# A change to a kernel

A Trainium2 kernel in Tile. Each change is traced through the code before it is run; then its result is given, and at the end why.

## The inputs

From the reference program:

~~~python
D_MODEL = 2048
BATCH = 1
SEQ = 512
DEPTH = 2
EXPAND = 2
D_INNER = EXPAND * D_MODEL
CONV_K = 4
EPS = 1e-6
LRU_WIDTH = D_INNER // 2
LRU_BLOCKS = 16
LRU_BLOCK = LRU_WIDTH // LRU_BLOCKS
LRU_C = 8.0
MLSTM_WIDTH = D_INNER - LRU_WIDTH
MLSTM_HEADS = 4
MLSTM_DV = MLSTM_WIDTH // MLSTM_HEADS
MLSTM_DQK = MLSTM_DV // 2
MLSTM_CHUNK = 64
MLSTM_GATE_IN = MLSTM_HEADS * (2 * MLSTM_DQK + MLSTM_DV)
EVEN_IN = LRU_WIDTH + MLSTM_WIDTH + D_INNER
SSD_HEADDIM = 64
SSD_HEADS = D_INNER // SSD_HEADDIM
SSD_GROUPS = 8
SSD_HPG = SSD_HEADS // SSD_GROUPS
SSD_STATE = 128
SSD_CHUNK = 128
SSD_CONV_DIM = D_INNER + 2 * SSD_GROUPS * SSD_STATE
SSD_IN = D_INNER + SSD_CONV_DIM + SSD_HEADS
N_EVEN = (DEPTH + 1) // 2
N_ODD = DEPTH // 2
kernel_name = "hybrid_rglru_mlstm_ssd_trunk"
~~~

The reference program's inputs, by name, type and shape:

~~~text
x: float32 [1, 512, 2048]
e_norm: float32 [1, 2048]
e_w_in: float32 [1, 2048, 8192]
e_conv_l_w: float32 [1, 4, 2048]
e_conv_l_b: float32 [1, 2048]
e_lru_wa: float32 [1, 16, 128, 128]
e_lru_ba: float32 [1, 2048]
e_lru_wx: float32 [1, 16, 128, 128]
e_lru_bx: float32 [1, 2048]
e_lru_lam: float32 [1, 2048]
e_conv_m_w: float32 [1, 4, 2048]
e_conv_m_b: float32 [1, 2048]
e_w_q: float32 [1, 4, 512, 256]
e_w_k: float32 [1, 4, 512, 256]
e_w_v: float32 [1, 4, 512, 512]
e_w_o: float32 [1, 4, 512, 512]
e_w_if: float32 [1, 4096, 8]
e_b_if: float32 [1, 8]
e_m_norm: float32 [1, 4, 512]
e_w_out: float32 [1, 4096, 2048]
o_norm: float32 [1, 2048]
o_w_in: float32 [1, 2048, 10304]
o_conv_w: float32 [1, 4, 6144]
o_conv_b: float32 [1, 6144]
o_dt_bias: float32 [1, 64]
o_a_log: float32 [1, 64]
o_d_skip: float32 [1, 64]
o_gnorm: float32 [1, 4096]
o_w_out: float32 [1, 4096, 2048]
final_norm: float32 [2048]
~~~

## The kernel

This version passes the check below.

~~~python
from contextlib import ExitStack
import numpy as np
import concourse.bass as bass
import concourse.tile as tile
from concourse import mybir
from concourse._compat import with_exitstack
F32 = mybir.dt.float32
F32R = mybir.dt.float32r
AF = mybir.ActivationFunctionType
ALU = mybir.AluOpType
PSUM = bass.MemoryType.PSUM
DRAM = bass.MemoryType.DRAM
P = 128
S = 512
D = 2048
KD = D // P
EPS = 1e-6
NH = 4
NG = 8
_W = [
    ("e_norm", 16),
    ("ident", 128), ("mask", 128), ("gsel", 36), ("o_norm", 16), ("f_norm", 16),
    ("cl_w", 64), ("cl_b", 16), ("ba", 16), ("bx", 16), ("lam", 16),
    ("cm_w", 64), ("cm_b", 16), ("m_norm", 16), ("b_i", 1), ("b_f", 1),
    ("oc_w", 192), ("oc_b", 48), ("dskip", 32), ("gnorm", 32),
    ("dt_b", 1), ("a_log", 1),
]
OFF = {}
_o = 0
for _n, _c in _W:
    OFF[_n] = (_o, _c)
    _o += _c
NPAR = _o
LAG = dict(P=6, rs=2, late=3, dtr=15, CB=5, xtr=4, st=3, yo=1, att_rs=3, vtr=2, aitr=12, num=4, pr=3)
QS = [(5, 10)] * (NG - 1) + [(3, 6)]
@with_exitstack
def trunk(ctx, tc, x_t, par, w_in0, w_qkvo, w_lru, w_if, w_out0, w_in1, w_out1, out):
    nc = tc.nc
    v, sc, gp, pe = nc.vector, nc.scalar, nc.gpsimd, nc.tensor
    MUL, ADD, SUB, MAX, MIN = ALU.mult, ALU.add, ALU.subtract, ALU.max, ALU.min
    cst = ctx.enter_context(tc.tile_pool(name="cst", bufs=1))
    wp = ctx.enter_context(tc.tile_pool(name="wp", bufs=3))
    pmm = ctx.enter_context(tc.tile_pool(name="pmm", bufs=3, space=PSUM))
    pax = ctx.enter_context(tc.tile_pool(name="pax", bufs=4, space=PSUM))
    pon = ctx.enter_context(tc.tile_pool(name="pon", bufs=1, space=PSUM))
    dr = ctx.enter_context(tc.tile_pool(name="dr", bufs=1, space=DRAM))
    def dma(o, i):
        return nc.sync.dma_start(o, i)
    prm = cst.tile([P, NPAR], F32, name="prm")
    def pc(name, j=0, n=1):
        o = OFF[name][0] + j
        return prm[:, o:o + n]
    ident = pc("ident", 0, 128)
    mask = pc("mask", 0, 128)
    eps = cst.tile([P, 1], F32, name="eps")
    v.memset(eps, EPS)
    ones_r = cst.tile([P, P], F32R, name="ones_r")
    ones = ones_r.bitcast(F32)
    r_bc = cst.tile([P, S], F32, name="r_bc")
    acc_t = cst.tile([P, KD, S], F32, name="acc")
    acc = [acc_t[:, k] for k in range(KD)]
    xh = [cst.tile([P, S], F32R, name=f"xh{k}") for k in range(KD)]
    xl = [cst.tile([P, S], F32R, name=f"xl{k}") for k in range(KD)]
    xpairs = list(zip(xh, xl))
    raws = [cst.tile([P, S + 3], F32, name=f"raw{i}") for i in range(2)]
    for t in raws:
        v.memset(t[:, 0:3], 0.0)
    raw_i = [0]
    def next_raw():
        raw_i[0] += 1
        return raws[raw_i[0] % len(raws)]
    gens = []
    def spawn(g):
        gens.append([0, g])
        step(gens[-1])
    def step(e):
        try:
            e[0] = next(e[1])
        except StopIteration:
            gens.remove(e)
    def tick():
        for e in list(gens):
            e[0] -= 1
            if e[0] <= 0:
                step(e)
    def drain():
        while gens:
            tick()
    def load_w(src, n=512, dst=None):
        with tc.high_priority(offset=3000):
            raw = wp.tile([P, 512], F32, tag="wraw", name="wraw")
            if dst is None:
                hi = wp.tile([P, 512], F32R, tag="whi", name="whi", bufs=4)
                lo = wp.tile([P, 512], F32R, tag="wlo", name="wlo", bufs=4)
            else:
                hi, lo = dst
            nc.sync.dma_start(raw[:, :n], src)
            sc.copy(hi[:, :n], raw[:, :n])
            v.tensor_tensor(lo[:, :n], raw[:, :n], hi[:, :n].bitcast(F32), op=SUB)
        return hi, lo
    def mm3(ps, w, mov, first, last):
        (wh, wl), (mh, ml) = w, mov
        pe.matmul(ps, wh, mh, start=first, stop=False)
        pe.matmul(ps, wh, ml, start=False, stop=False)
        pe.matmul(ps, wl, mh, start=False, stop=last)
    def proj(ps, chunks, mov):
        n = len(mov)
        i = 0
        for c, src in enumerate(chunks):
            hi, lo = load_w(src)
            for kk in range(4):
                ks = slice(kk * P, (kk + 1) * P)
                mm3(ps, (hi[:, ks], lo[:, ks]), mov[i], i == 0, i == n - 1)
                i += 1
            if c < len(chunks) - 1:
                tick()
    def split(hi, lo, src):
        sc.copy(hi, src)
        v.tensor_tensor(lo, src, hi.bitcast(F32), op=SUB)
    def mmt(name="mm"):
        return pmm.tile([P, S], F32, tag="mm", name=name)
    def axt(name="ax"):
        return pax.tile([P, S], F32, tag="ax", name=name)
    def recip(dst, src, w=S):
        for o in range(0, w, P):
            v.reciprocal(dst[:, o:o + P], src[:, o:o + P])
    def rstd(dst, ssq, n):
        hi, lo = st("rh", F32R), st("rl", F32R)
        split(hi, lo, ssq)
        yield LAG["rs"]
        ps = axt("rs")
        pe.matmul(ps, ones_r, hi, start=True, stop=False)
        pe.matmul(ps, ones_r, lo, start=False, stop=True)
        tmp = st("std")
        sc.activation(tmp, ps, AF.Sqrt, bias=eps, scale=1.0 / n)
        recip(dst, tmp)
    def log1p(dst, e, t1, t2):
        v.tensor_scalar(t1, e, 2.0, None, op0=ADD)
        v.reciprocal(t1, t1)
        v.tensor_tensor(t1, e, t1, op=MUL)
        v.tensor_tensor(t2, t1, t1, op=MUL)
        v.tensor_scalar(dst, t2, 1.0 / 15, 1.0 / 13, op0=MUL, op1=ADD)
        for c in (11, 9, 7, 5, 3, 1):
            v.tensor_tensor(dst, dst, t2, op=MUL)
            v.tensor_scalar(dst, dst, 1.0 / c, None, op0=ADD)
        v.scalar_tensor_tensor(dst, t1, 2.0, dst, op0=MUL, op1=MUL)
    def softplus(dst, x, s, t0, t1, t2):
        v.scalar_tensor_tensor(t0, x, -1.0, x, op0=MUL, op1=MAX)
        sc.activation(t0, t0, AF.Exp, scale=-1.0)
        log1p(dst, t0, t1, t2)
        v.tensor_scalar(t0, x, s, 0.0, op0=MUL, op1=MAX)
        v.tensor_tensor(dst, dst, t0, op=ADD)
    def evac(o, a, b, op):
        with tc.high_priority(offset=1000):
            v.tensor_tensor(o, a, b, op=op)
    def conv(dst, raw, w, b):
        sc.activation(dst, raw[:, 3:3 + S], AF.Identity, bias=b, scale=w[:, 3:4])
        for i in range(3):
            v.scalar_tensor_tensor(dst, raw[:, i:i + S], w[:, i:i + 1], dst, op0=MUL, op1=ADD)
    def prenorm(k, norm):
        sc.mul(xh[k], acc[k], pc(norm, k))
        v.scalar_tensor_tensor(xl[k], acc[k], pc(norm, k), xh[k].bitcast(F32), op0=MUL, op1=SUB)
    def sumsq(src, first, ssq, sq, eng=gp):
        if first:
            sc.activation(ssq, src, AF.Square)
        else:
            sc.activation(sq, src, AF.Square)
            eng.tensor_tensor(ssq, ssq, sq, op=ADD)
    def outproj(w_out, g, ys, js, done=None):
        for j in js:
            ps = mmt("po")
            proj(ps, [w_out[j, g]], ys)
            evac(acc[j], acc[j], ps, ADD)
            if done is not None:
                done(j)
            tick()
    def cols(w, j):
        return [w[j, c] for c in range(4)]
    qd = [dr.tile([2, P, S], F32, name=f"qd{h}") for h in range(NH)]
    kd = [dr.tile([2, P, S], F32, name=f"kd{h}") for h in range(NH)]
    vd = [dr.tile([P, 4, S], F32, name=f"vd{h}") for h in range(NH)]
    od = [dr.tile([4, P, S], F32, name=f"od{h}") for h in range(NH)]
    md = dr.tile([2 * NH, S], F32, name="md")
    pL0 = tc.tile_pool(name="L0", bufs=1)
    L0 = pL0.__enter__()
    sp = [L0, 7]
    def st(name="s", dt=F32):
        return sp[0].tile([P, S], dt, tag="s", name=name, bufs=sp[1])
    nlam = L0.tile([P, 16], F32, name="nlam")
    aiT = L0.tile([P, 16], F32, name="aiT")
    ln = [L0.tile([P, 16], F32, name=f"ln{i}") for i in range(3)]
    n0 = OFF["ident"][0]
    dma(prm[:, :n0], par[:, :n0])
    dma(acc_t[:, 0:1], x_t[:, 0:1])
    dma(acc_t[:, 1:2], x_t[:, 1:2])
    for k in range(2, KD, 2):
        dma(acc_t[:, k:k + 2], x_t[:, k:k + 2])
        if k == 4:
            dma(prm[:, n0:], par[:, n0:])
    for k in range(KD):
        prenorm(k, "e_norm")
    v.tensor_scalar(ones_r, mask, 0.0, 1.0, op0=MUL, op1=ADD)
    ssq0 = [st("ssq0"), st("ssq0b")]
    for k in range(KD):
        sumsq(acc[k], k < 2, ssq0[k % 2], None if k < 2 else st("sq"), gp if k % 2 else v)
    def yslot(name):
        return (L0.tile([P, S], F32R, tag="yh", name=name + "h", bufs=8),
                L0.tile([P, S], F32R, tag="yl", name=name + "l", bufs=8))
    pA = tc.tile_pool(name="A", bufs=1)
    PA = pA.__enter__()
    wif = PA.tile([P, 32, 8], F32, name="wif")
    dma(wif, w_if)
    ps_g = pon.tile([P, S], F32, tag="on", name="ps_g")
    v.memset(ps_g, 0.0)
    gcount = [0]
    def gate_mm(kt, rhs):
        for i in range(4):
            pe.matmul(ps_g[32 * i:32 * i + 8, :], wif[:, kt[i]], rhs[i],
                      start=(gcount[0] == 0), stop=(gcount[0] == 7), tile_position=(0, 32 * i))
        gcount[0] += 1
    for h in range(NH):
        xm, xc = [], []
        for t in range(4):
            j = 4 * h + t
            ps = mmt("xm")
            proj(ps, cols(w_in0, 16 + j), xpairs)
            if j == 0:
                v.tensor_tensor(ssq0[0], ssq0[0], ssq0[1], op=ADD)
                spawn(rstd(r_bc, ssq0[0], D))
                drain()
            raw = next_raw()
            evac(raw[:, 3:], ps, r_bc, MUL)
            m = yslot("xm")
            split(m[0], m[1], raw[:, 3:])
            xm.append(m)
            a = st("ca")
            conv(a, raw, pc("cm_w", 4 * j, 4), pc("cm_b", j))
            s = st("cs")
            sc.activation(s, a, AF.Sigmoid)
            v.tensor_tensor(a, a, s, op=MUL)
            c = yslot("xc")
            split(c[0], c[1], a)
            xc.append(c)
            tick()
            if j == 0:
                softplus(nlam, pc("lam", 0, 16), -1.0, *ln)
                v.tensor_scalar(nlam, nlam, -8.0, None, op0=MUL)
        zm = []
        for t in range(4):
            j = 4 * h + t
            ps = mmt("zm")
            proj(ps, cols(w_in0, 48 + j), xpairs)
            z = PA.tile([P, S], F32, tag="zm", name="zm", bufs=4)
            evac(z, ps, r_bc, MUL)
            s = st("zs")
            sc.activation(s, z, AF.Sigmoid)
            v.scalar_tensor_tensor(z, z, pc("m_norm", j), s, op0=MUL, op1=MUL)
            zm.append(z)
            tick()
        def vgen(vt, h, t):
            yield LAG["vtr"]
            pt = axt("vtr")
            for s in range(4):
                pe.transpose(pt[:, s * P:(s + 1) * P], vt[:, s * P:(s + 1) * P], ident)
            vn = PA.tile([P, 4, P], F32, tag="vn", name="vn", bufs=2)
            sc.copy(vn.rearrange("p a b -> p (a b)"), pt)
            dma(vd[h][:, :, t * P:(t + 1) * P], vn)
        def ggen(kt, rhs):
            yield 2
            gate_mm(kt, rhs)
        vts = []
        for t in range(4):
            ps = mmt("v")
            proj(ps, [w_qkvo[h, 4 + t]], xm)
            vt = PA.tile([P, S], F32, tag="vt", name="vt", bufs=5)
            sc.copy(vt, ps)
            vts.append(vt)
            spawn(vgen(vt, h, t))
            tick()
        spawn(ggen([16 + 4 * h + t for t in range(4)], vts))
        for t in range(4):
            ps = mmt("o")
            proj(ps, [w_qkvo[h, 8 + t]], xm)
            s = st("os")
            sc.activation(s, ps, AF.Sigmoid)
            v.tensor_tensor(zm[t], zm[t], s, op=MUL)
            dma(od[h][t], zm[t])
            tick()
        qk = []
        for t in range(4):
            ps = mmt("qk")
            proj(ps, [w_qkvo[h, t]], xc)
            q = PA.tile([P, S], F32, tag="qk", name="qk", bufs=4)
            if t < 2:
                sc.copy(q, ps)
                dma(qd[h][t], q)
            else:
                sc.activation(q, ps, AF.Copy, scale=1.0 / 16)
                dma(kd[h][t - 2], q)
            qk.append(q)
            tick()
        spawn(ggen([2 * h, 2 * h + 1, 8 + 2 * h, 9 + 2 * h], qk))
    def gates():
        g_s = st("gs")
        sc.copy(g_s, ps_g)
        yield 1
        pg = axt("pg")
        pe.matmul(pg[0:36], pc("gsel", 0, 36), g_s, start=True, stop=True)
        g_i, g_f, g_t0, g_t1, g_t2 = [st(f"g{i}")[0:4] for i in range(5)]
        g_G = st("gG")[0:4]
        v.tensor_scalar(g_i, pg[0:4], pc("b_i")[0:4], None, op0=ADD)
        sc.copy(g_f, pg[32:36])
        v.tensor_scalar(g_f, g_f, pc("b_f")[0:4], None, op0=ADD)
        softplus(g_G, g_f, -1.0, g_t0, g_t1, g_t2)
        for c in range(4):
            cs = slice(c * P, (c + 1) * P)
            v.tensor_tensor_scan(g_t0[:, cs], ones[0:4], g_G[:, cs],
                                 0.0 if c == 0 else g_t0[:, c * P - 1:c * P], op0=MUL, op1=ADD)
        v.tensor_tensor(g_i, g_i, g_t0, op=ADD)
        v.tensor_tensor_scan(g_t1, g_i, g_i, 0.0, op0=MAX, op1=MAX)
        v.tensor_tensor(g_t2, g_t0, g_t1, op=SUB)
        sc.activation(g_t2, g_t2, AF.Exp)
        dma(md[0:NH], g_t1)
        dma(md[NH:2 * NH], g_t2)
        yield LAG["aitr"]
        pt = axt("aitr")
        for s in range(4):
            pe.transpose(pt[:, 4 * s:4 * s + 4], g_i[:, s * P:(s + 1) * P], ident[0:4, 0:4])
        sc.copy(aiT, pt[:, 0:16])
    def lru_tile(j, out_y):
        ps = mmt("xl")
        proj(ps, cols(w_in0, j), xpairs)
        raw = next_raw()
        evac(raw[:, 3:], ps, r_bc, MUL)
        xc = PB.tile([P, S], F32, tag="xc", name="xc", bufs=2)
        conv(xc, raw, pc("cl_w", 4 * j, 4), pc("cl_b", j))
        ch = PB.tile([P, S], F32R, tag="ch", name="ch", bufs=1)
        cl = PB.tile([P, S], F32R, tag="cl", name="cl", bufs=1)
        split(ch, cl, xc)
        tick()
        psz = mmt("zl")
        proj(psz, cols(w_in0, 32 + j), xpairs)
        z = PB.tile([P, S], F32, tag="z", name="z", bufs=1)
        evac(z, psz, r_bc, MUL)
        spawn(lru_gates(j, xc, ch, cl, z, out_y))
        tick()
    def lru_gates(j, xc, ch, cl, z, out_y):
        yield LAG["pr"]
        wh, wl = load_w(w_lru[j], 256)
        pr, pi = axt("pr"), axt("pi")
        for b, pg in ((0, pr), (1, pi)):
            ws = slice(b * P, (b + 1) * P)
            mm3(pg, (wh[:, ws], wl[:, ws]), (ch, cl), True, True)
        r = st("r")
        i = st("i")
        s = st("zs")
        sc.activation(r, pr, AF.Sigmoid, bias=pc("ba", j))
        sc.activation(i, pi, AF.Sigmoid, bias=pc("bx", j))
        sc.activation(s, z, AF.Sigmoid)
        v.tensor_tensor(z, z, s, op=MUL)
        v.tensor_tensor(i, i, xc, op=MUL)
        v.tensor_scalar(r, r, nlam[:, j:j + 1], None, op0=MUL)
        a = st("a")
        sc.activation(a, r, AF.Exp)
        sc.activation(r, r, AF.Tanh, scale=-1.0)
        a2 = st("a2")
        sc.activation(a2, a, AF.Square)
        v.scalar_tensor_tensor(r, a2, 1.0, r, op0=ADD, op1=MUL)
        sc.activation(r, r, AF.Sqrt)
        v.tensor_tensor(i, i, r, op=MUL)
        v.tensor_tensor_scan(r, a, i, 0.0, op0=MUL, op1=ADD)
        v.tensor_tensor(r, r, z, op=MUL)
        y = yslot("yl")
        split(y[0], y[1], r)
        out_y.append(y)
    def attention(h, out_y):
        def at(name):
            return PB.tile([P, S], F32, tag="at", name=name, bufs=6)
        q = [at("q") for _ in range(2)]
        k = [at("k") for _ in range(2)]
        for t in range(2):
            dma(q[t], qd[h][t])
            dma(k[t], kd[h][t])
        M, em = at("M"), at("em")
        dma(M, md[h].partition_broadcast(P))
        dma(em, md[NH + h].partition_broadcast(P))
        yield LAG["P"]
        pt = []
        for j in range(4):
            n = S - j * P
            p = PB.tile([P, n], F32, tag=f"P{j}", name="Pt", bufs=1)
            v.tensor_scalar(p, M[:, j * P:], aiT[:, 4 * j + h:4 * j + h + 1], 0.0, op0=SUB, op1=MAX)
            sc.activation(p, p, AF.Exp, scale=-1.0)
            gp.tensor_tensor(p[:, :P], p[:, :P], mask, op=MUL)
            pt.append(p)
        yield 1
        for j in range(4):
            n = S - j * P
            ps = axt("S")
            for t in range(2):
                pe.matmul(ps[:, :n], k[t][:, j * P:(j + 1) * P], q[t][:, j * P:],
                          start=(t == 0), stop=(t == 1))
            v.tensor_tensor(pt[j], pt[j], ps[:, :n], op=MUL)
            if j == 1:
                yield 1
        psum = st("psum")
        sc.copy(psum, pt[0])
        for j in range(1, 4):
            gp.tensor_tensor(psum[:, j * P:], psum[:, j * P:], pt[j], op=ADD)
        yield LAG["num"]
        hs = []
        for t in range(4):
            pn = axt("num")
            V = PB.tile([P, 4, P], F32, tag="V", name="V", bufs=2)
            dma(V, vd[h][:, :, t * P:(t + 1) * P])
            for j in range(4):
                pe.matmul(pn[:, j * P:], V[:, j], pt[j], start=(j == 0), stop=(j == 3))
            if t == 0:
                pd = axt("den")
                pe.matmul(pd, ones, psum, start=True, stop=True)
                ad = st("ad")
                sc.activation(ad, pd, AF.Abs)
                v.tensor_tensor(em, em, ad, op=MAX)
                recip(em, em)
                ssq = st("ssq")
            hh = at("h")
            v.tensor_tensor(hh, pn, em, op=MUL)
            hs.append(hh)
            sumsq(hh, t == 0, ssq, None if t == 0 else st("sq"))
            yield 1
        yield LAG["att_rs"]
        yield from rstd(ssq, ssq, S)
        for t in range(4):
            og = PB.tile([P, S], F32, tag="og", name="og", bufs=1)
            dma(og, od[h][t])
            v.tensor_tensor(og, og, ssq, op=MUL)
            v.tensor_tensor(hs[t], hs[t], og, op=MUL)
            y = yslot("ym")
            split(y[0], y[1], hs[t])
            out_y.append(y)
    drain()
    pA.__exit__(None, None, None)
    pB = tc.tile_pool(name="B", bufs=1)
    PB = pB.__enter__()
    spawn(gates())
    for g in range(4):
        yl, ym = [], []
        for t in range(4):
            lru_tile(4 * g + t, yl)
            if t == 0:
                spawn(attention(g, ym))
        while len(ym) < 4:
            tick()
        ssq1 = st("ssq1") if g == 3 else None
        def last(j):
            prenorm(j, "o_norm")
            sumsq(acc[j], j == 0, ssq1, None if j == 0 else st("sq"))
        outproj(w_out0, 4 + g, ym, range(KD))
        assert len(yl) == 4
        outproj(w_out0, g, yl, range(KD), done=last if g == 3 else None)
    dad = dr.tile([64, S], F32, name="dad")
    ed = dr.tile([64, S], F32, name="ed")
    dcd = dr.tile([64, 2], F32, name="dcd")
    ps = mmt("dt")
    proj(ps, cols(w_in1, 80), xpairs)
    spawn(rstd(r_bc, ssq1, D))
    drain()
    pB.__exit__(None, None, None)
    pL0.__exit__(None, None, None)
    L1 = ctx.enter_context(tc.tile_pool(name="L1", bufs=1))
    sp[0], sp[1] = L1, 6
    def lt(tag, bufs=1, shape=(P, S), dt=F32):
        return L1.tile(list(shape), dt, tag=tag, name=tag, bufs=bufs)
    dasT, dtT, dwT = [lt(n, shape=(P, 4, 64)) for n in ("dasT", "dtT", "dwT")]
    dcb = lt("dcb", shape=(P, 64, 2))
    na = lt("na", shape=(P, 1))[0:64]
    dc = lt("dc", shape=(P, 2))[0:64]
    def dtgen():
        d0 = st("d0")[0:64]
        dt = st("dt")[0:64]
        t0, t1, t2 = st("t0")[0:64], st("t1")[0:64], st("t2")[0:64]
        v.tensor_tensor(d0, ps[0:64], r_bc[0:64], op=MUL)
        v.tensor_scalar(d0, d0, pc("dt_b")[0:64], None, op0=ADD)
        softplus(dt, d0, 1.0, t0, t1, t2)
        sc.activation(na, pc("a_log")[0:64], AF.Exp)
        v.tensor_scalar(na, na, -1.0, None, op0=MUL)
        v.tensor_scalar(t0, dt, na, None, op0=MUL)
        for c in range(4):
            cs = slice(c * P, (c + 1) * P)
            v.tensor_tensor_scan(d0[:, cs], ones[0:64], t0[:, cs], 0.0, op0=MUL, op1=ADD)
            sc.activation(t1[:, cs], d0[:, cs], AF.Exp, scale=-1.0, bias=d0[:, (c + 1) * P - 1:(c + 1) * P])
        dma(dad, d0)
        sc.activation(t2, d0, AF.Exp)
        dma(ed, t2)
        v.tensor_copy(dc, t2.rearrange("p (c l) -> p c l", l=P)[:, 1:3, P - 1])
        dma(dcd, dc)
        dma(dcb.rearrange("p a b -> p (a b)"), dcd.rearrange("a b -> (a b)").partition_broadcast(P))
        v.tensor_tensor(t1, t1, dt, op=MUL)
        yield LAG["dtr"]
        for src, dst in ((d0, dasT), (dt, dtT), (t1, dwT)):
            pt = axt("dtr")
            for c in range(4):
                pe.transpose(pt[:, c * 64:(c + 1) * 64], src[:, c * P:(c + 1) * P], ident[0:64, 0:64])
            sc.copy(dst.rearrange("p a b -> p (a b)"), pt[:, 0:256])
    def yslot1(name):
        return lt("yh", 6, dt=F32R), lt("yl", 6, dt=F32R)
    def xbc(j, dst):
        ps = mmt("xbc")
        proj(ps, cols(w_in1, 32 + j), xpairs)
        raw = next_raw()
        evac(raw[:, 3:], ps, r_bc, MUL)
        conv(dst, raw, pc("oc_w", 4 * j, 4), pc("oc_b", j))
        s = st("xs")
        sc.activation(s, dst, AF.Sigmoid)
        v.tensor_tensor(dst, dst, s, op=MUL)
    def bcgen(G):
        Bt, Ct = G["Bt"], G["Ct"]
        CB, Bn = lt("CB", shape=(P, 4, P)), lt("Bn", shape=(P, 3 * P))
        G["CB"], G["Bn"] = CB, Bn
        yield LAG["CB"]
        ps = axt("CB")
        for c in range(4):
            cs = slice(c * P, (c + 1) * P)
            pe.matmul(ps[:, cs], Bt[:, cs], Ct[:, cs], start=True, stop=True)
        v.tensor_tensor(CB, ps.rearrange("p (c l) -> p c l", l=P),
                        mask.unsqueeze(1).to_broadcast([P, 4, P]), op=MUL)
        ps = axt("Btr")
        for c in range(3):
            cs = slice(c * P, (c + 1) * P)
            pe.transpose(ps[:, cs], Bt[:, cs], ident)
        sc.copy(Bn, ps[:, :3 * P])
    def pair(G, t, xs):
        Ct, CB, Bn = G["Ct"], G["CB"], G["Bn"]
        j = 4 * G["g"] + t
        h0 = 2 * j
        pts = []
        dabs = []
        for e in range(2):
            dab = lt("dab", 2)
            dma(dab, dad[h0 + e].partition_broadcast(P))
            dabs.append(dab)
        E = lt("E", 1)
        dma(E[0:64], ed[h0].partition_broadcast(64))
        dma(E[64:128], ed[h0 + 1].partition_broadcast(64))
        yield LAG["xtr"]
        ps = axt("xtr")
        for c in range(4):
            cs = slice(c * P, (c + 1) * P)
            pe.transpose(ps[:, cs], xs[:, cs], ident)
        p4 = ps.rearrange("p (c h d) -> p c h d", h=2, d=64)
        xdt = lt("xdt", 2, (P, 4, P))
        xw = lt("xw", 2, (P, 3, P))
        v.tensor_tensor(xw.rearrange("p c (h d) -> p c h d", d=64), p4[:, 0:3],
                        dwT[:, 0:3, h0:h0 + 2].unsqueeze(3).to_broadcast([P, 3, 2, 64]), op=MUL)
        v.tensor_tensor(xdt.rearrange("p c (h d) -> p c h d", d=64), p4,
                        dtT[:, :, h0:h0 + 2].unsqueeze(3).to_broadcast([P, 4, 2, 64]), op=MUL)
        for e in range(2):
            pt = lt("Pt", 2, (P, 4, P))
            for c in range(4):
                v.tensor_scalar(pt[:, c], dabs[e][:, c * P:(c + 1) * P], dasT[:, c, h0 + e:h0 + e + 1], 0.0,
                                op0=SUB, op1=MIN)
            sc.activation(pt, pt, AF.Exp)
            v.tensor_tensor(pt, pt, CB, op=MUL)
            pts.append(pt)
        yield LAG["st"]
        pst = axt("st")
        for c in range(3):
            cs = slice(c * P, (c + 1) * P)
            pe.matmul(pst[:, cs], Bn[:, cs], xw[:, c], start=True, stop=True)
        Sx = lt("Sx", 1, (P, 3, P))
        sc.copy(Sx[:, 0], pst[:, 0:P])
        for c in (1, 2):
            v.tensor_tensor(Sx[:, c].rearrange("p (h d) -> p h d", d=64),
                            Sx[:, c - 1].rearrange("p (h d) -> p h d", d=64),
                            dcb[:, h0:h0 + 2, c - 1].unsqueeze(2).to_broadcast([P, 2, 64]), op=MUL)
            v.tensor_tensor(Sx[:, c], Sx[:, c], pst[:, c * P:(c + 1) * P], op=ADD)
        pd = axt("yd")
        for c in range(4):
            for e in range(2):
                pe.matmul(pd[e * 64:(e + 1) * 64, c * P:(c + 1) * P], xdt[:, c, e * 64:(e + 1) * 64],
                          pts[e][:, c], start=True, stop=True)
        v.scalar_tensor_tensor(xs, xs, pc("dskip", j), pd, op0=MUL, op1=ADD)
        yield LAG["yo"]
        po = axt("yo")
        for c in range(1, 4):
            cs = slice(c * P, (c + 1) * P)
            pe.matmul(po[:, cs], Sx[:, c - 1], Ct[:, cs], start=True, stop=True)
        v.tensor_tensor(E[:, P:], E[:, P:], po[:, P:], op=MUL)
        v.tensor_tensor(xs[:, P:], xs[:, P:], E[:, P:], op=ADD)
        G["y"][t] = xs
    def ztile(G, t):
        j = 4 * G["g"] + t
        ps = mmt("z")
        proj(ps, cols(w_in1, j), xpairs)
        z = lt("z", 1)
        evac(z, ps, r_bc, MUL)
        s = st("zs")
        sc.activation(s, z, AF.Sigmoid)
        v.tensor_tensor(z, z, s, op=MUL)
        def fin():
            while G["y"][t] is None:
                yield 1
            y = G["y"][t]
            v.tensor_tensor(y, y, z, op=MUL)
            if t == 0:
                G["ssq"] = lt("ssq")
            sumsq(y, t == 0, G["ssq"], None if t == 0 else st("sq"))
            G["n"] += 1
        spawn(fin())
    def late(G):
        while G["n"] < 4:
            yield 1
        yield LAG["late"] if G["g"] < NG - 1 else 1
        ssq = G["ssq"]
        yield from rstd(ssq, ssq, S)
        for t in range(4):
            y = G["y"][t]
            v.scalar_tensor_tensor(y, y, pc("gnorm", 4 * G["g"] + t), ssq, op0=MUL, op1=MUL)
            if G["g"] == NG - 1 and t >= 2:
                p = xpairs[KD - 4 + t]
            else:
                p = yslot1("y")
            split(p[0], p[1], y)
            G["out"].append(p)
    spawn(dtgen())
    prev = None
    for g in range(NG):
        G = dict(g=g, y=[None] * 4, n=0, out=[])
        G["Bt"], G["Ct"] = lt("Bt"), lt("Ct")
        xbc(32 + g, G["Bt"])
        tick()
        xbc(40 + g, G["Ct"])
        spawn(bcgen(G))
        tick()
        def q(lo, hi):
            if prev is not None and hi > lo:
                assert len(prev["out"]) == 4
                outproj(w_out1, prev["g"], prev["out"], range(lo, hi))
        for t in range(4):
            xs = lt("xs", 5)
            xbc(4 * g + t, xs)
            spawn(pair(G, t, xs))
            tick()
            if t == 1:
                q(0, QS[g][0])
        for t in range(4):
            ztile(G, t)
            tick()
            if t == 1:
                q(*QS[g])
        spawn(late(G))
        q(QS[g][1], KD)
        prev = G
    drain()
    wl = [load_w(w_out1[j, NG - 1], dst=xpairs[j] if j < KD - 2 else None) for j in range(KD)]
    H = S // 2
    for hf in range(2):
        hs = slice(hf * H, (hf + 1) * H)
        ssq = st("ssq2")[:, :H]
        for j in range(KD):
            pst = mmt("po")
            for kk in range(4):
                ks = slice(kk * P, (kk + 1) * P)
                y = prev["out"][kk]
                mm3(pst[:, :H], (wl[j][0][:, ks], wl[j][1][:, ks]), (y[0][:, hs], y[1][:, hs]), kk == 0, kk == 3)
            a = acc[j][:, hs]
            evac(a, a, pst[:, :H], ADD)
            sumsq(a, j == 0, ssq, None if j == 0 else st("sq")[:, :H])
            sc.mul(a, a, pc("f_norm", j))
        r = r_bc[:, hs]
        ps = axt("rs")
        pe.matmul(ps[:, :H], ones, ssq, start=True, stop=True)
        std = st("std")[:, :H]
        sc.activation(std, ps[:, :H], AF.Sqrt, bias=eps, scale=1.0 / D)
        recip(r, std, H)
        for j in range(KD):
            a = acc[j][:, hs]
            (gp if j in (2, 3, 6, 7, 11) else v).tensor_tensor(a, a, r, op=MUL)
            if j % 4 == 3:
                dma(out[hf, :, j - 3:j + 1], acc_t[:, j - 3:j + 1, hs])
def _cm(vec):
    return np.ascontiguousarray(vec.reshape(-1, P).T)
def _wpack(w, nch):
    k, n = w.shape
    return np.ascontiguousarray(
        w.reshape(nch, 4, P, n // P, P).transpose(3, 0, 2, 1, 4)).reshape(n // P, nch, P, 4 * P)
def _taps(w):
    t, c = w.shape
    return np.ascontiguousarray(w.reshape(t, c // P, P).transpose(2, 1, 0)).reshape(P, -1)
def _col(vec, at=0):
    o = np.zeros((P, 1), np.float32)
    o[at:at + vec.shape[0], 0] = vec
    return o
def _pack(i):
    i = {k: np.asarray(a) for k, a in i.items()}
    gsel = np.zeros((P, 36), np.float32)
    for b in range(4):
        for c in range(2 * NH):
            gsel[32 * b + c, c if c < NH else 32 + c - NH] = 1.0
    par = {
        "ident": np.eye(P, dtype=np.float32),
        "mask": np.triu(np.ones((P, P), np.float32)),
        "gsel": gsel,
        "e_norm": _cm(i["e_norm"][0]), "o_norm": _cm(i["o_norm"][0]), "f_norm": _cm(i["final_norm"]),
        "cl_w": _taps(i["e_conv_l_w"][0]), "cl_b": _cm(i["e_conv_l_b"][0]),
        "ba": _cm(i["e_lru_ba"][0]), "bx": _cm(i["e_lru_bx"][0]), "lam": _cm(i["e_lru_lam"][0]),
        "cm_w": _taps(i["e_conv_m_w"][0]), "cm_b": _cm(i["e_conv_m_b"][0]),
        "m_norm": _cm(i["e_m_norm"][0].reshape(-1)),
        "b_i": _col(i["e_b_if"][0, :NH]), "b_f": _col(i["e_b_if"][0, NH:]),
        "oc_w": _taps(i["o_conv_w"][0]), "oc_b": _cm(i["o_conv_b"][0]),
        "dskip": _cm(np.repeat(i["o_d_skip"][0], 64)), "gnorm": _cm(i["o_gnorm"][0]),
        "dt_b": _col(i["o_dt_bias"][0]), "a_log": _col(i["o_a_log"][0]),
    }
    par = np.concatenate([par[n] for n, _ in _W], axis=1)
    w_if = i["e_w_if"][0].reshape(32, P, 2 * NH).transpose(1, 0, 2)
    qkvo = np.stack([
        np.concatenate([_wpack(i[n][0, h], 1)[:, 0] for n in ("e_w_q", "e_w_k", "e_w_v", "e_w_o")])
        for h in range(NH)])
    w1 = i["o_w_in"][0]
    w1 = np.concatenate([w1, np.zeros((D, 64), np.float32)], axis=1)
    return {
        "x_t": np.ascontiguousarray(i["x"][0].T.reshape(KD, P, S).transpose(1, 0, 2)),
        "par": np.ascontiguousarray(par),
        "w_in0": _wpack(i["e_w_in"][0], 4),
        "w_qkvo": np.ascontiguousarray(qkvo),
        "w_lru": np.concatenate([i["e_lru_wa"][0], i["e_lru_wx"][0]], axis=2),
        "w_if": np.ascontiguousarray(w_if),
        "w_out0": _wpack(i["e_w_out"][0], 8),
        "w_in1": _wpack(w1, 4),
        "w_out1": _wpack(i["o_w_out"][0], 8),
    }
def kernel(**inputs):
    import concourse.bacc as bacc
    from concourse.bass_utils import run_bass_kernel_spmd
    packed = _pack(inputs)
    nc = bacc.Bacc("TRN2", target_bir_lowering=False, num_devices=1)
    arrays, args = {}, []
    for name, a in packed.items():
        arrays[f"in_{name}_dram"] = a
        args.append(nc.dram_tensor(f"in_{name}_dram", a.shape, F32, kind="ExternalInput").ap())
    args.append(nc.dram_tensor("out_0_dram", (2, P, KD, S // 2), F32, kind="ExternalOutput").ap())
    with tile.TileContext(nc) as tc:
        trunk(tc, *args)
    r = run_bass_kernel_spmd(nc, [arrays], core_ids=[0])
    o = r.results[0]["out_0_dram"]
    return np.ascontiguousarray(o.transpose(0, 3, 2, 1)).reshape(1, S, D)
~~~

## The check

Each version is built for the chip and then run in the instruction-level simulator with its race detector on. The run must end, and the outputs must be finite and agree with the reference within bounds. A version can fail by a data race, a semaphore race, a deadlock, NaN or inf, wrong values, a read of memory that it has not written, or a refusal by the build. The simulator fills memory that was never written with NaN and refuses most reads of bytes that still belong to an earlier tile. Tile gives a tile its slot at its first write; tiles of one tag take their slots in the order in which the code first writes them, while other ready work may be reordered; a deadlock over slots is found when the kernel is built.

## Change 1, to the kernel above

~~~diff
--- before.py
+++ after.py
@@ -31,7 +31,7 @@
     OFF[_n] = (_o, _c)
     _o += _c
 NPAR = _o
-LAG = dict(P=6, rs=2, late=3, dtr=15, CB=5, xtr=4, st=3, yo=1, att_rs=3, vtr=2, aitr=12, num=4, pr=3)
+LAG = dict(P=2, rs=2, late=3, dtr=15, CB=5, xtr=4, st=3, yo=1, att_rs=3, vtr=2, aitr=12, num=4, pr=3)
 QS = [(5, 10)] * (NG - 1) + [(3, 6)]
 @with_exitstack
 def trunk(ctx, tc, x_t, par, w_in0, w_qkvo, w_lru, w_if, w_out0, w_in1, w_out1, out):
@@ -300,6 +300,7 @@
             qk.append(q)
             tick()
         spawn(ggen([2 * h, 2 * h + 1, 8 + 2 * h, 9 + 2 * h], qk))
+    ready = []
     def gates():
         g_s = st("gs")
         sc.copy(g_s, ps_g)
@@ -322,6 +323,7 @@
         sc.activation(g_t2, g_t2, AF.Exp)
         dma(md[0:NH], g_t1)
         dma(md[NH:2 * NH], g_t2)
+        ready.append(True)
         yield LAG["aitr"]
         pt = axt("aitr")
         for s in range(4):
@@ -381,6 +383,8 @@
         for t in range(2):
             dma(q[t], qd[h][t])
             dma(k[t], kd[h][t])
+        while not ready:
+            yield 1
         M, em = at("M"), at("em")
         dma(M, md[h].partition_broadcast(P))
         dma(em, md[NH + h].partition_broadcast(P))
@@ -443,21 +447,26 @@
     pB = tc.tile_pool(name="B", bufs=1)
     PB = pB.__enter__()
     spawn(gates())
+    pend = None
     for g in range(4):
         yl, ym = [], []
+        spawn(attention(g, ym))
         for t in range(4):
             lru_tile(4 * g + t, yl)
-            if t == 0:
-                spawn(attention(g, ym))
-        while len(ym) < 4:
-            tick()
-        ssq1 = st("ssq1") if g == 3 else None
-        def last(j):
-            prenorm(j, "o_norm")
-            sumsq(acc[j], j == 0, ssq1, None if j == 0 else st("sq"))
-        outproj(w_out0, 4 + g, ym, range(KD))
-        assert len(yl) == 4
-        outproj(w_out0, g, yl, range(KD), done=last if g == 3 else None)
+            if t == 0 and pend is not None:
+                assert len(pend[0]) == 4 and len(pend[1]) == 4
+                outproj(w_out0, g - 1, pend[0], range(KD))
+                outproj(w_out0, 3 + g, pend[1], range(KD))
+        pend = (yl, ym)
+    while len(ym) < 4:
+        tick()
+    outproj(w_out0, 7, ym, range(KD))
+    assert len(yl) == 4
+    ssq1 = st("ssq1")
+    def last(j):
+        prenorm(j, "o_norm")
+        sumsq(acc[j], j == 0, ssq1, None if j == 0 else st("sq"))
+    outproj(w_out0, 3, yl, range(KD), done=last)
     dad = dr.tile([64, S], F32, name="dad")
     ed = dr.tile([64, S], F32, name="ed")
     dcd = dr.tile([64, 2], F32, name="dcd")
~~~

### Trace

1. The diff, hunk by hunk:
 - `LAG["P"]` goes from 6 to 2: the delay between the q, k, M, em loads and the P tiles.
 - `ready = []` is added: a Python list, no memory.
 - `ready.append(True)` enters `gates` after the two `md` stores and before `yield LAG["aitr"]`.
 - `attention` gets `while not ready: yield 1` before the `M`/`em` loads (tag `at`, 6 slots; DRAM tile `md`).
 - The group loop now spawns `attention(g, ym)` before the first `lru_tile`. It puts off both out-projections of group g-1 until after `lru_tile(4*g)`, held in `pend`; group 3 is finished after the loop. Tags `yh`/`yl` (8 slots), `s` (7), `mm`, `ax`, and tensor `acc` are touched.

2. Tick arithmetic. `spawn` steps a generator at once, and `tick` subtracts 1 and steps at zero or below, in list order. `lru_tile` has two `proj` calls over four chunks, each giving 3 ticks, plus one `tick()` after each: 8 ticks in all. `drain()` before pool B leaves `gens` empty, so `gates` is first and `attention(0)` second.

3. Does `md` have its data before attention reads it? `spawn(gates())` copies `ps_g` and yields 1. `spawn(attention(0, ym))` issues the q and k loads, finds `ready` empty and yields 1. At tick 1, after chunk 0 of `lru_tile(0)`, `gates` steps first: it emits `dma(md[0:NH], g_t1)` and `dma(md[NH:2 * NH], g_t2)`, appends to `ready`, and yields 12. In the same tick attention sees `ready` and emits `dma(M, md[h].partition_broadcast(P))`. The stores come earlier in program order, so Tile's tracked read-after-write makes the loads wait. The `md` half is closed.

4. What else does attention take from `gates`? The P block has `v.tensor_scalar(p, M[:, j * P:], aiT[:, 4 * j + h:4 * j + h + 1], 0.0, op0=SUB, op1=MAX)`. The only writer of `aiT` is `sc.copy(aiT, pt[:, 0:16])`, after `yield LAG["aitr"]` with `aitr=12`. `aiT` is allocated as `L0.tile([P, 16], F32, name="aiT")`, with no memset and no load.

5. Order before the change: `gates` steps at tick 1, so its copy falls at tick 13. Attention was spawned after `lru_tile(0)`, at tick 8, and its lag of 6 put the P block at tick 14. The write preceded the read by one tick.

6. Order after the change: attention yields `LAG["P"]` = 2 at tick 1. Tick 2 leaves 1, tick 3 leaves 0, so the P block runs at tick 3, still inside the first `proj` of `lru_tile(0)`. Four `tensor_scalar` instructions read `aiT` columns 0, 4, 8 and 12 as scalar operands. The transposes and the copy that fill `aiT` are emitted at tick 13, ten ticks later.

7. Can anything put the write ahead of that read? The `ready` flag is appended before the 12-tick yield, so it covers only `md`. Tile derives dependencies from the order in which code accesses the tile: a read followed by a write becomes write-after-read, which holds the copy behind the read. Reordering cannot repair it. At the read, no instruction has written `aiT`, and the tile has not even received a slot by a first write. The fault is fixed by the Python trace and is independent of timing.

8. Do later groups repeat it? `attention(1)` is spawned at tick 32, after four tiles, and reads at about tick 34, past tick 13. Only group 0 is affected.

9. Are the asserts on `pend` met? At g=1 they run at tick 40. `lru_gates(3)` was spawned before the last tick of tile 3 with lag 3, so it finished early in tile 4. `attention(0)` needs 3 ticks, then 1, 1, 4, four single yields, 3 and 2: about tick 18. Both lists hold 4. The same spacing serves g=2 and g=3, with more ticks from the projections.

10. Can `yh`/`yl` lock up? At g=1 the 8 slots hold group 0's `yl` and `ym`. `lru_gates(4)` is spawned with lag 3 and its `yslot` falls on the second tick of the first deferred `outproj`. That write needs a slot released by the matmuls of the last `j` of this `outproj`. Those matmuls need `mm`, `wraw`, `whi`, `wlo` and `acc`; for g below 3 `outproj` takes no `s` tile and reads nothing from `lru_gates(4)`. The blocked copy may be overtaken by ready work. `attention(1)` then writes four more pairs; the last of these five needs a slot of `pend[1]`, freed by the second `outproj`, which does not depend on it either. No cycle is seen.

11. `acc` is updated in place by `evac(acc[j], acc[j], ps, ADD)`. The weight indices `g - 1` and `3 + g` match the old `g` and `4 + g` for the previous group, and 7 and 3 match for the last. `last` still runs in the final out-projection, after the last `xpairs` readers of layer 0. The `at` tag is not crowded, since `attention(0)` ends well before `attention(1)` starts. Pool sizes are unchanged.

12. Weighing: the deferred out-projections and the `md` handshake hold up. The read of `aiT` at tick 3, before its sole write at tick 13, is certain on every schedule. The expected first failure is a read of memory never written, reported when the tile is read without a writer or when the simulator meets those bytes. Wrong values in P would only be the consequence.

Verdict before the run: it reads memory that it has not written, or goes out of bounds (chance of passing: 3 in 100).

### Result

The version read memory that it had not written, or went out of bounds.

~~~text
RuntimeError: Attempt to read data for sbuf tensor aiT_135 (id: 46) accessed memory that's uninitialized
~~~

## Trying a fix

Steps 4 to 7 already found this: the message's aiT_135 is the tile `aiT`, read by the P block of group 0 at tick 3, before its only writer at tick 13. The flag must be raised after `sc.copy(aiT, pt[:, 0:16])`, where it still covers both `md` stores.

~~~diff
--- before.py
+++ after.py
@@ -324,5 +324,4 @@
         dma(md[0:NH], g_t1)
         dma(md[NH:2 * NH], g_t2)
-        ready.append(True)
         yield LAG["aitr"]
         pt = axt("aitr")
@@ -330,4 +329,5 @@
             pe.transpose(pt[:, 4 * s:4 * s + 4], g_i[:, s * P:(s + 1) * P], ident[0:4, 0:4])
         sc.copy(aiT, pt[:, 0:16])
+        ready.append(True)
     def lru_tile(j, out_y):
         ps = mmt("xl")
~~~

`gates` stands first in `gens`, so the flag rises at tick 13 and attention(0) emits its P block at tick 15, behind the write. It then ends at tick 30, before attention(1) at tick 32 and the assert at tick 40. The `s` tag peaks near six of seven slots. What remains is the `yh`/`yl` wait inside the deferred out-projections: five new pairs wait for old ones whose last matmuls do not depend on them, so a pass is likely. Chance of passing: 83 in 100.

The patched version passed the check.

The run confirms that with `aiT` written at tick 13 and read at tick 15 the check passes (not run on a chip). It does not show that a `yh`/`yl` wait occurred. The patch cures the fault but orders more than needed: group 0's `M` and `em` loads lose their start at tick 1. "The flag must be raised after" the copy is too strong: a second wait before `pt = []`, for a second append made after the copy, would also serve, and the first append could stay where it was.

## Why change 1 failed

Tile takes dependencies from traced order: a read traced before the write gets no data edge from it, and the write waits as write-after-read. Before the change only a margin of one tick, 13 against 14, protected these lines; no flag or wait stood there.

By the code, a chip would be harmed too: group 0's P tiles would be computed from whatever bytes the tile's memory held (not run).

The trace in hindsight. The forecast was right, and steps 4 to 7 decided it. Recounted, their ticks hold, as do 8 ticks per `lru_tile`, tick 34 for the P block of `attention(1)`, about tick 18 for the end of `attention(0)` in the failing version (30 in the patched version), and the second `outproj` tick for the `yslot` of `lru_gates(4)`. The first result bears on the open choice in step 12: by its wording, an access met uninitialized bytes. It also shows that the build found no slot deadlock, the conclusion of step 10, though not each link of its argument. The patched version keeps the deferred out-projections and `num=4`, and from `attention(1)` on the same ticks, and it builds and passes. That supports the conclusion of step 10, no slot deadlock, though not each link of its argument.

To carry over. When the spawn or a lag of a generator changes, on the side that reads or on the side that writes, list every tile that the resumed code reads and recount the tick of each write that it needs. A generator's readiness flag protects only what it traced before its append, or after it with no `yield` between.
